# A change to a kernel

A Trainium2 kernel in raw Bass. Each change is traced through the code before it is run; then its result is given, and at the end why.

## The inputs

From the reference program:

~~~python
D_MODEL = 1024
BATCH = 1
SEQ = 512
DEPTH = 2
GRID_W = 64
CTX_LEN = 256
N_MIXERS = 4
MIX_CONV = 0
MIX_POOL = 1
MIX_MLA = 2
MIX_CHUNK = 3
BRANCH = D_MODEL
EPS = 1e-6
CONV_WIDTH = 31
POOL_WINDOWS = (2, 4, 8, 16)
POOL_GROUP = BRANCH // len(POOL_WINDOWS)
MLA_HEADS = D_MODEL // 128
MLA_NOPE = 128
MLA_ROPE = 64
MLA_V = 128
MLA_Q_RANK = 3 * D_MODEL // 8
MLA_KV_RANK = D_MODEL // 4
MLA_KVC = MLA_KV_RANK + MLA_ROPE
MLA_SCALE = (MLA_NOPE + MLA_ROPE) ** -0.5
ROPE_THETA = 10000.0
Q_BLOCK = 128
CHUNK = 128
CHUNK_GROUPS = 8
CHUNK_GC = BRANCH // CHUNK_GROUPS
N_MIXERS_2 = 2
FOURIER_GROUPS = 4
FOURIER_GROUP_DIM = D_MODEL // FOURIER_GROUPS
RET_HEADS = 4
RET_QK_DIM = D_MODEL // RET_HEADS
RET_V_DIM = 2 * RET_QK_DIM
RET_CHUNK = 128
ROPE_BASE = 10000.0
D_FF = -(-8 * D_MODEL // (3 * 256)) * 256
_drawn_inputs = setup_inputs
def setup_inputs(seed=0):
    out = dict(first_inputs(seed))
    for name, value in second_inputs(seed + 1).items():
        if name != "x":
            out[name + "_2"] = value
    return out
def setup_inputs(seed=0):
    import zlib
    import numpy as np
    out = dict(_drawn_inputs(seed))
    spreads = {}
    factors = {'norm_g': 3.66,
     'b_mod': 6.531,
     'cv_db': 8.0,
     'cv_ln_g': 8.0,
     'cv_ln_b': 24.666,
     'pl_scale': 6.11,
     'b_ada_2': 3.622,
     'norm_mix_g_2': 56.96,
     'norm_ffn_g_2': 7.585,
     'final_norm_g_2': 7.746,
     'b_ada_final_2': 4.284}
    for name, (base, spread) in spreads.items():
        noise = np.random.default_rng([zlib.crc32(name.encode()), seed]).standard_normal(out[name].shape)
        drawn = base * np.exp(spread * noise) if base else spread * noise
        out[name] = jnp.asarray(drawn.astype(out[name].dtype))
    for name, factor in factors.items():
        out[name] = (out[name] * factor).astype(out[name].dtype)
    return out
~~~

## The kernel

This version passes the check below. Parts that the changes do not touch are left out, as marked.

~~~python
from contextlib import ExitStack
import numpy as np
import concourse.bass as bass
from concourse import mybir
F32 = mybir.dt.float32
F32R = mybir.dt.float32r
ALU = mybir.AluOpType
ACT = mybir.ActivationFunctionType
P = 128
T = 512
D = 1024
DC = D // P
EPS = 1e-6
TAPS = 31
HALO = TAPS // 2
ROW = T + 2 * HALO
WINDOWS = (2, 4, 8, 16)
PAD = WINDOWS[-1] // 2
GROUPS = 4
GD = D // GROUPS
HEADS = 4
DK = D // HEADS
DV = 2 * DK
FF = -(-8 * D // (3 * 256)) * 256
FC = FF // P
PARTS = (8, 8, FC - 16)
SLOTS = 4
UNIT = 1024
MOD_COLS = 20 * DC
MOD_GROUPS = MOD_COLS // 4
MOD_1 = 12
V_C = 0
V_BIAS = V_C + 2 * DC
V_GAIN = V_BIAS + MOD_COLS
V_DW = V_GAIN + 7 * DC
V_DB = V_DW + TAPS * DC
V_LNG = V_DB + DC
V_LNB = V_LNG + DC
V_POOL = V_LNB + DC
V_COLS = V_POOL + DC
DVE_CHUNKS = ((0,), (2, 3), (4, 5), (6, 7))
# ... lines 42 to 48 stand in the diff
BY_VECTOR = 2
def due(j, first):
    upto = lambda j: 0 if j < first else min(j + 1, 2 * (j - first + 1))
    return range(upto(j - 1), upto(j))
def sums_before(m):
    return max(m - 1, 1)
def starts(parts):
    at, found = 0, {}
    for name, n in parts:
        found[name] = at
        at += n
    return found, at
def head_order(of):
    out = []
    for h in range(HEADS):
        out += [of("qk", h), of("v", h), of("sc", h)]
        if 0 < h < HEADS - 1:
            out.append(of("ro", h - 1))
        out += [of("g", h), of("av", h)]
    return out + [of("ro", HEADS - 2), of("ro", HEADS - 1)]
def both_ffn(layer, n_in, n_out):
    return [x for p, n in enumerate(PARTS)
            for x in ((f"in{layer}{p}", n_in(n)), (f"out{layer}{p}", n_out))]
U0, N_UNITS = starts(
    [("cv_ab", 16), ("cv_g", 8), ("cv_out", 8), ("pl_v", 8), ("pl_g", 8), ("pl_grp", 4), ("pl_out", 8),
     ("fr_2", 4), ("fr_out", 8)] + both_ffn(0, lambda n: 2 * n, 8)
    + head_order(lambda kind, h: (f"{kind}{h}", 0 if kind in ("sc", "av") else 4))
    + both_ffn(1, lambda n: 2 * n, 8))
R0, _ = starts(
    [("cv_ab", 16), ("cv_g", 8), ("cv_out", 8), ("pl_v", 8), ("pl_g", 8), ("pl_grp", 8), ("pl_out", 8),
     ("fr_1", 8), ("fr_2", 12), ("fr_out", 8)] + both_ffn(0, lambda n: 2 * n, 8)
# ... lines 80 to 83 left out
ffn_z = lambda layer: [(f"f{layer}{p}", n) for p, n in enumerate(PARTS)]
# ... lines 85 to 96 left out
STATS = ["n0", "cv", "n1", "n2", "n3", "n4"] + [f"h{h}" for h in range(HEADS)] + ["n5", "n6"]
ST = {name: i for i, name in enumerate(STATS)}
AHEAD = ('n2',)
XA0 = {s: DC * i for i, s in enumerate(AHEAD)}
SS0, _ = starts([x for s in STATS if s not in ("n0", "cv") for x in (
    [(s + "m", 3), (s, 4)] if s[0] == "h" else [(s, DC if s in AHEAD else DC - 1)])])
SQ0, _ = starts([(s, 4 if s[0] == "h" else DC) for s in STATS])
SPREAD = {s: i for i, s in enumerate(s for s in STATS if s != "n2")}
# ... lines 105 to 108 left out
def build_program(nc, t):
    with ExitStack() as ctx:
        sem = lambda name: ctx.enter_context(nc.semaphore(name))
        sb = lambda name, shape, dt=F32: ctx.enter_context(nc.sbuf_tensor(name, shape, dt))
# ... lines 113 to 119 left out
        sq = sb("sq", [P, T])
        ssum = sb("ssum", [P, T])
# ... lines 122 to 124 left out
        ones = sb("ones", [P, P])
        vec = sb("vec", [P, V_COLS])
# ... lines 127 to 175 left out
        ps = lambda name: ctx.enter_context(nc.psum_tensor(name, [P, T], F32))
        bank = [ps(f"bank{b}") for b in range(SLOTS)]
        ps_stat, ps_bc = ps("ps_stat"), ps("ps_bc")
        fr_bank = bank + [ps_bc, ps_stat] + bank[2:]
# ... lines 180 to 198 left out
        sq_ready, sum_step, sq_used = sem("sq_ready"), sem("sum_step"), sem("sq_used")
# ... lines 200 to 204 left out
        stat_done, std_ready, rstd_ready, bc_done, mean_done, centered, scaled = (
            sem(n) for n in ("stat_done", "std_ready", "rstd_ready", "bc_done", "mean_done", "centered", "scaled"))
# ... lines 207 to 224 left out
        def _(sp):
            def four(name, a, first, width=UNIT, i=0, per_u=SLOTS, per_a=SLOTS, fresh=False):
                for s in range(SLOTS):
                    if not fresh:
                        sp.wait_ge(lo_done, per_u * i + (U0[name] + s + 1 - SLOTS))
                    src = a[bass.ds(per_a * i + (first + s), 1)].rearrange("a p n -> p (a n)")
                    sp.dma_start(w_raw[:, s, 0:width], src).then_inc(raw_in[s], 16)
# ... lines 232 to 247 left out
            sp.dma_start(vec[:], t["vectors"]).then_inc(vec_in, 16)
# ... lines 249 to 280 left out
            four("pl_grp", t["pl_grp"], 0, width=2 * GD)
# ... lines 282 to 286 left out
            four("fr_2", t["dft_token"], 0, width=2 * TW)
            four(later("fr_out", 0), t["fr_out"], 0)
            mods(19)
            four(later("fr_out", 1), t["fr_out"], SLOTS)
# ... lines 291 to 294 left out
            def ffn(layer, g):
                first_in = 0
                for p, n in enumerate(PARTS):
                    with sp.Fori(0, n // 2) as i:
                        four(f"in{layer}{p}", t[f"ff_in{layer}"], first_in, i=i)
                        if layer == 0:
                            mods(g, i)
                    if layer == 0:
                        g += n // 2
                    first_in += 2 * n
                    src, first_out = (t[f"ff_out{layer}"], 8 * p) if n == 8 else (t[f"ff_tail{layer}"], 0)
                    with sp.Fori(0, 2) as i:
                        four(f"out{layer}{p}", src, first_out, width=n * P, i=i)
                        if layer == 0:
                            mods(g, i)
                    if layer == 0:
# ... lines 311 to 342 left out
        def _(pool):
            pool.memset(ident[:], 0.0)
            pool.memset(ones[:], 1.0)
# ... lines 346 to 379 left out
            def tap(k):
                product = (sq, diag)[(k - 1) % 2]
                if k < ACT_TAPS:
                    pool.wait_ge(pool_tap, k)
                    pool.tensor_scalar(product[:], cv_y[:, ROW + k:ROW + k + T],
                                       vec[:, V_DW + DC * k + 1:V_DW + DC * k + 2], None,
# ... lines 386 to 392 left out
            pool.tensor_scalar(cv_acc[:, 1, :], cv_y[:, ROW:ROW + T], vec[:, V_DW + 1:V_DW + 2],
                               vec[:, V_DB + 1:V_DB + 2], ALU.mult, ALU.add).then_inc(pool_tap, 1)
            for i in range(1, 4):
                y_and_lo_parts(i, 4 * i - 3)
            first = U0["cv_g"]
            for q in range(2):
                lo_part(first + SLOTS + 2 * q, 2 * q)
                lo_part(first + SLOTS + 2 * q + 1, 2 * q + 1)
# ... lines 401 to 404 left out
            first = U0["cv_out"]
            with pool.Fori(0, (U0["fr_2"] - first) // SLOTS) as i:
                for s in range(SLOTS):
                    lo_part(SLOTS * i + (first + s), s)
# ... lines 409 to 412 left out
            first = U0["fr_out"]
            with pool.Fori(0, (N_UNITS - first) // SLOTS) as i:
                for s in range(SLOTS):
                    lo_part(SLOTS * i + (first + s), s)
        @block.scalar
        def _(act):
# ... lines 419 to 425 left out
            def square(stat, c, src, i=0, per=0):
                if SS0[stat] + c:
                    act.wait_ge(sum_step, per * i + (SS0[stat] + c))
                if c == 0 and ST[stat]:
                    act.wait_ge(stat_done, i + ST[stat])
                act.activation(sq[:], src, ACT.Square).then_inc(sq_ready, 1)
            def load_table(function):
                act.activation(spare[:], eps[:], function)
            def std(stat, n):
                act.wait_ge(stat_done, stat + 1)
                act.wait_ge(const_ready, 1)
                act.activation(stdev[:], ps_stat[:, 0:4], ACT.Sqrt, bias=eps[:], scale=1.0 / n).then_inc(std_ready, 1)
            def norm(n):
                for c in range(DC):
                    act.wait_ge(m_ready, H0[n] + c + 1)
                    act.activation(h_hi[:, c, :], m_buf[:, c % 2, :], ACT.Identity,
                                   bias=mod[:, SHIFT[n] + c:SHIFT[n] + c + 1]).then_inc(hh_ready, 1)
            def hi(dst, q):
                act.activation(dst, z_buf[:, q, :], ACT.Copy).then_inc(zh_ready, 1)
            def shift_hi(n, scale):
                act.activation(sh[:, :, 0], mod[:, SHIFT[n]:SHIFT[n] + DC], ACT.Copy, scale=scale).then_inc(sh_hi, 1)
# ... lines 447 to 450 left out
            def out(name, stat, ahead=None, first=0, shift=None):
                for j in range(DC):
                    if stat is not None:
                        if j == 0:
                            load_table(ACT.Sqrt)
                        wait_left(act, name, j)
                        square(stat, j, x[:, j, :])
                    if ahead is not None:
                        if j == first and shift:
                            act.wait_ge(aff_ready, int(stat[1]))
                            shift_hi(int(stat[1]), shift)
                        scaled_hi(ahead, int(stat[1]), due(j, first))
                    if name != "pl_out" or j < SLOTS:
                        refill(name, j)
            act.wait_ge(const_ready, 1)
            act.wait_ge(vec_in, 16)
            act.activation(c_2[:], vec[:, V_C + DC:V_C + 2 * DC], ACT.Silu)
            act.activation(c_1[:], vec[:, V_C:V_C + DC], ACT.Silu).then_inc(c_ready, 1)
            load_table(ACT.Sqrt)
            for c in range(DC):
# ... lines 471 to 474 left out
                act.activation((sq, rb)[c % 2][:], x[:, c, :], ACT.Square).then_inc(sq_ready, 1)
            def first_mods(c):
                act.wait_ge(first_sum, 2 * c + 2)
                act.wait_ge(gain_ready, 1)
                act.activation(aff[:, c:c + 1], mraw[:, DC + c:DC + c + 1], ACT.Identity,
                               bias=mod[:, DC + c:DC + c + 1],
                               scale=vec[:, V_GAIN + c:V_GAIN + c + 1]).then_inc(first_mod, 1)
                act.activation(mod[:, c:c + 1], mraw[:, c:c + 1], ACT.Identity,
                               bias=vec[:, V_BIAS + c:V_BIAS + c + 1]).then_inc(first_mod, 1)
# ... lines 484 to 486 left out
            def first_h(c):
# ... lines 488 to 493 left out
                m = (ps_stat, ps_bc)[c % 2]
# ... lines 495 to 501 left out
            std(ST["n0"], D)
# ... lines 503 to 505 left out
            act.activation(rb[:], ps_bc[:], ACT.Copy).then_inc(rb_ready, 1)
# ... lines 507 to 525 left out
            def products(k, n):
                for m in range(k, k + n):
# ... lines 528 to 530 left out
                    act.activation((sq, diag)[(m - 1) % 2][:], cv_y[:, ROW + m:ROW + m + T], ACT.Copy,
                                   scale=vec[:, V_DW + DC * m + 1:V_DW + DC * m + 2]).then_inc(product_ready, 1)
# ... lines 533 to 544 left out
            for c in range(DC):
# ... lines 546 to 548 left out
                act.activation((sq, ssum)[c % 2][:], cv_acc[:, c, :], ACT.Square).then_inc(sq_ready, 1)
            std(ST["cv"], D)
# ... lines 551 to 553 left out
            for c in range(DC + 1):
                if c in (2, 5):
                    gate_tile(SLOTS + 2 + c // 3)
                if c < DC:
                    act.wait_ge(scaled, c + 1)
                    act.activation(cv_acc[:, c, :], cv_acc[:, c, :], ACT.Silu, bias=vec[:, V_LNB + c:V_LNB + c + 1],
                                   scale=vec[:, V_LNG + c:V_LNG + c + 1]).then_inc(ln_silu, 1)
# ... lines 561 to 564 left out
            std(ST["n1"], D)
            norm(1)
# ... lines 567 to 587 left out
            out("pl_out", "n2", ahead=f_hi, shift=float(T))
# ... lines 589 to 593 left out
            std(ST["n2"], D)
            act.wait_ge(rstd_ready, ST["n2"] + 1)
# ... lines 596 to 624 left out
            out("fr_out", "n3")
            std(ST["n3"], D)
            norm(3)
            def ffn(layer, stat):
                for p, n in enumerate(PARTS):
                    name = f"in{layer}{p}"
# ... lines 631 to 640 left out
                    out(f"out{layer}{p}", stat if p == len(PARTS) - 1 else None)
            ffn(0, "n4")
            std(ST["n4"], D)
            norm(4)
# ... lines 645 to 667 left out
            def head_squares(h, n):
                for j in range(4):
                    act.wait_ge(centered, 4 * h + (DC + 4 * n + j + 1))
                    square(f"h{n}", j, yh[:, j, :], h, SS0["h1"] - SS0["h0"])
# ... lines 672 to 677 left out
            def middle(h, n):
# ... lines 679 to 684 left out
                for half in range(2):
# ... lines 686 to 688 left out
                    if half == 0:
                        refill(f"qk{n + 1}", 2, h, UH)
                        std(h + ST[f"h{n}"], DV)
# ... lines 692 to 710 left out
            std(ST[f"h{h}"], DV)
# ... lines 712 to 721 left out
            for j in range(DC):
                wait_left(act, name, j)
                square("n5", j, x[:, j, :])
                if j % 2:
                    refill(name, j // 2)
            std(ST["n5"], D)
            norm(5)
            ffn(1, "n6")
            std(ST["n6"], D)
            for c in range(DC):
                act.wait_ge(m_ready, H0[6] + c + 1)
                act.activation(x[:, c, :], m_buf[:, c % 2, :], ACT.Identity,
                               bias=mod[:, SHIFT[6] + c:SHIFT[6] + c + 1]).then_inc(out_ready, 1)
        @block.vector
        def _(v):
            steps = {"mod": 0}
            def add_bias(a, n):
                v.wait_ge(msum_copied, -(-(a + n) // 4) - G_START)
                v.tensor_tensor(mod[:, a:a + n], mraw[:, a:a + n], vec[:, V_BIAS + a:V_BIAS + a + n],
                                ALU.add).then_inc(mod_step, 1)
                steps["mod"] += 1
            def prepare(n):
                add_bias(SHIFT[n], 2 * DC)
                v.wait_ge(mod_step, steps["mod"])
                v.scalar_tensor_tensor(aff[:], mod[:, SHIFT[n] + DC:SHIFT[n] + 2 * DC], 1.0,
                                       vec[:, V_GAIN + n * DC:V_GAIN + (n + 1) * DC], ALU.add,
                                       ALU.mult).then_inc(aff_ready, 1)
            def gate(n, j):
                c = SHIFT[n] + 2 * DC + j
                return mod[:, c:c + 1]
            def add_square(stat, c, i=0, per=0, per_sq=0):
# ... lines 753 to 763 stand in the diff
                v.wait_ge(sh_hi, SH[n])
                v.scalar_tensor_tensor(sh[:, :, 1], mod[:, SHIFT[n]:SHIFT[n] + DC], scale, sh[:, :, 0].bitcast(F32),
                                       ALU.mult, ALU.subtract).then_inc(sh_lo, 1)
            def scaled_lo(dst_hi, dst_lo, stat, chunks):
                for c in chunks:
                    v.wait_ge(xa_hi, XA0[stat] + c + 1)
                    v.scalar_tensor_tensor(dst_lo[:, c, :], x[:, c, :], aff[:, c:c + 1], dst_hi[:, c, :].bitcast(F32),
                                           ALU.mult, ALU.subtract).then_inc(xa_lo, 1)
            def inverse(stat):
# ... lines 773 to 780 stand in the diff
                for c in range(DC + 1):
                    if c < DC:
                        if c >= 2:
                            v.wait_ge(hl_ready if lo else out_ready, (H0[n] if lo else 0) + c - 1)
                        v.scalar_tensor_tensor(m_buf[:, c % 2, :], x[:, c, :], aff[:, c:c + 1], ps_bc[:],
                                               ALU.mult, ALU.mult).then_inc(m_ready, 1)
                    if c and lo:
                        v.wait_ge(hh_ready, H0[n] + c)
                        v.scalar_tensor_tensor(h_lo[:, c - 1, :], m_buf[:, (c - 1) % 2, :],
                                               mod[:, SHIFT[n] + c - 1:SHIFT[n] + c],
                                               h_hi[:, c - 1, :].bitcast(F32), ALU.add,
                                               ALU.subtract).then_inc(hl_ready, 1)
            def sum_mods(g, i=0):
                sum_blocks(g, range(SLOTS), i)
                end_mods(g, i)
            def sum_blocks(g, blocks, i=0):
                if g > G_START:
                    v.wait_ge(msum_copied, i + (g - G_START))
                for s in blocks:
                    v.wait_ge(mods_in[s], 16 * i + 16 * (g - G_START + 1))
                    v.tensor_tensor_reduce(out=mods_ring[:, s, :], in0=mods_ring[:, s, :], in1=c_all[:], scale=1.0,
                                           scalar=0.0, op0=ALU.mult, op1=ALU.add,
                                           accum_out=mtmp[:, s:s + 1]).then_inc(msum_step, 1)
            def end_mods(g, i=0):
                v.wait_ge(msum_step, SLOTS * i + SLOTS * (g - G_START + 1))
                dst = mraw[:, 4 * g:4 * g + 4] if isinstance(i, int) else mraw[:, bass.ds(4 * i + 4 * g, 4)]
                v.tensor_copy(dst, mtmp[:]).then_inc(msum_copied, 1)
            def c_diagonal(column):
                for k in range(DC):
                    v.tensor_scalar(c_diag[:, k * P:(k + 1) * P], ident[:], column(k), None,
                                    ALU.mult).then_inc(c_diag_ready, 1)
            def z_free(z, i=0, per=0):
                if not isinstance(i, int) or per * i + z >= 2:
                    v.wait_ge(zl_ready, per * i + (z - 1))
            def lo(dst, hi, z, q, i=0, per=0):
                v.wait_ge(zh_ready, per * i + (z + 1))
# ... lines 817 to 825 stand in the diff
                    else:
                        wait_unit(v, name, j // per_unit)
                    v.scalar_tensor_tensor(x[:, j, :], bank[j % SLOTS][:], gate(n, j), x[:, j, :],
                                           ALU.mult, ALU.add).then_inc(left[j % SLOTS], 1)
                    if stat is not None and j < (DC if ahead else DC - 1):
                        add_square(stat, j)
                    if ahead is not None:
                        if j == first and shift:
                            shift_lo(int(stat[1]), shift)
                        scaled_lo(*ahead, stat, due(j, first))
            def first_sums(c):
                for n in (2 * c, 2 * c + 1):
                    col = DC * (n % 2) + n // 2
                    v.wait_ge(first_in[n % FIRST_PLACES], 16 * (n // FIRST_PLACES + 1))
                    v.tensor_tensor_reduce(out=first_place(n), in0=first_place(n), in1=c_all[:], scale=1.0, scalar=0.0,
                                           op0=ALU.mult, op1=ALU.add,
                                           accum_out=mraw[:, col:col + 1]).then_inc(first_sum, 1)
            def first_m(c):
                v.wait_ge(first_mod, 2 * c + 1)
                v.scalar_tensor_tensor(m_buf[:, c % 2, :], x[:, c, :], aff[:, c:c + 1], ps_bc[:],
                                       ALU.mult, ALU.mult).then_inc(m_ready, 1)
            def first_lo(c):
                v.wait_ge(hh_ready, c + 1)
                h = h_hi[:, c, :].bitcast(F32)
                if c < BY_VECTOR:
                    v.scalar_tensor_tensor(h_lo[:, c, :], m_buf[:, c % 2, :], mod[:, c:c + 1], h, ALU.add,
                                           ALU.subtract).then_inc(hl_ready, 1)
                else:
                    v.tensor_tensor(h_lo[:, c, :], (ps_stat, ps_bc)[c % 2][:], h, ALU.subtract).then_inc(hl_ready, 1)
# ... lines 855 to 858 left out
            v.scalar_tensor_tensor(mod[:, DC:2 * DC], vec[:, V_BIAS + DC:V_BIAS + 2 * DC], 1.0,
                                   vec[:, V_GAIN:V_GAIN + DC], ALU.add, ALU.mult).then_inc(gain_ready, 1)
            for p in range(DC // 2):
# ... lines 862 to 864 left out
                v.tensor_tensor((ssum, diag)[p % 2][:], sq[:], rb[:], ALU.add).then_inc(x_sum, 1)
            inverse(ST["n0"])
# ... lines 867 to 877 left out
            sum_mods(G_START)
            acc = (ps_bc, ps_stat)
            def first_tap(q, c, k, bias=True):
                y, weight = cv_y[:, c * ROW + k:c * ROW + k + T], vec[:, V_DW + DC * k + c:V_DW + DC * k + c + 1]
                if bias:
                    v.tensor_scalar(acc[q][:], y, weight, vec[:, V_DB + c:V_DB + c + 1], ALU.mult,
# ... lines 884 to 886 left out
            def later_tap(q, c, k, out=None):
                if isinstance(k, int):
                    y, weight = cv_y[:, c * ROW + k:c * ROW + k + T], vec[:, V_DW + DC * k + c:V_DW + DC * k + c + 1]
                else:
                    y, weight = cv_y[:, bass.ds(k + c * ROW, T)], vec[:, bass.ds(DC * k + (V_DW + c), 1)]
                v.scalar_tensor_tensor(acc[q][:] if out is None else out, y, weight, acc[q][:], ALU.mult,
# ... lines 893 to 895 left out
            first_tap(1, 0, 1, bias=False)
            with v.Fori(1, TAPS // 2 - 1) as i:
                for q in range(2):
                    v.wait_ge(tap_done, 2 * i + (q - 1))
                    later_tap(q, 0, 2 * i + q)
            for k in range(TAPS - 3, TAPS):
                v.wait_ge(tap_done, k - 1)
                later_tap(k % 2, 0, k, cv_acc[:, 0, :] if k == TAPS - 2 else None)
            v.wait_ge(tap_done, TAPS)
            v.tensor_tensor(cv_acc[:, 0, :], acc[0][:], cv_acc[:, 0, :], ALU.add).then_inc(tap_done, 1)
            done = TAPS + 1
            for chunks in DVE_CHUNKS[1:]:
                first = PE_TAPS if chunks == DVE_CHUNKS[-1] else 0
                last = TAPS - 1
                v.wait_ge(y_ready, chunks[-1] + 1)
                for q, c in enumerate(chunks):
                    v.wait_ge(tap_done, done + (q - 1 if done > TAPS + 1 else 0))
                    first_tap(q, c, first)
                with v.Fori(first + 1, last) as k:
                    for q, c in enumerate(chunks):
                        v.wait_ge(tap_done, 2 * k + (done + q + 1 - 2 * (first + 1)))
                        later_tap(q, c, k)
                for q, c in enumerate(chunks):
                    v.wait_ge(tap_done, done + 2 * (last - first - 1) + q + 1)
                    later_tap(q, c, last, cv_acc[:, c, :])
                done += 2 * (TAPS - first)
            assert done == TAPS_LEFT, done
            v.wait_ge(pe_taps, 1)
# ... lines 924 to 931 stand in the diff
                    v.scalar_tensor_tensor(cv_acc[:, c, :], bank[2][:], -1.0 / D, cv_acc[:, c, :],
                                           ALU.mult, ALU.add).then_inc(centered, 1)
                if c >= 2 and c % 2 == 0:
                    v.wait_ge(sq_ready, SQ0["cv"] + c)
# ... lines 936 to 944 stand in the diff
                    v.tensor_tensor(cv_acc[:, c, :], cv_acc[:, c, :], ps_bc[:], ALU.mult).then_inc(scaled, 1)
                if 1 <= c <= DC:
                    n = c - 1
                    v.wait_ge(ln_silu, n + 1)
                    z_free(Z0["cv"] + n)
                    v.tensor_tensor(z_buf[:, n % 2, :], cv_acc[:, n, :], cv_g[:, n, :], ALU.mult).then_inc(z_ready, 1)
# ... lines 951 to 959 stand in the diff
            ws = 1
            sum_mods(10)
            sum_mods(11)
            add_bias(SHIFT[1] + 2 * DC, DC)
            v.wait_ge(hh_ready, 2 * DC)
            v.wait_ge(hl_ready, 2 * DC)
            c_diagonal(lambda k: c_2[:, k:k + 1])
            v.wait_ge(cnt_in, 16)
            for j in range(DC):
                w = WINDOWS[j // 2]
                wait_left(v, "pl_v", j)
                src, span, length = pl_v[:, j % 2, :], 1, T + 2 * PAD
                while span < w:
                    length -= span
                    dst = pl_s[:, span.bit_length() % 2, :]
                    v.tensor_tensor(dst[:, 0:length], src[:, 0:length], src[:, span:span + length],
                                    ALU.add).then_inc(win_step, 1)
                    ws += 1
                    v.wait_ge(win_step, ws)
                    src, span = dst, 2 * span
                first = PAD - w // 2
                z_free(Z0["pv"] + j)
                v.tensor_tensor(z_buf[:, j % 2, :], src[:, first:first + T], pl_cnt[:, j // 2, :],
                                ALU.mult).then_inc(win_step, 1)
                ws += 1
                v.wait_ge(win_step, ws)
                v.tensor_tensor(z_buf[:, j % 2, :], z_buf[:, j % 2, :], pl_v[:, j % 2, PAD:PAD + T],
# ... lines 987 to 989 left out
            for g in range(12, 16):
                sum_mods(g)
            prepare(2)
            for j in range(DC + 1):
                if j < DC:
# ... lines 995 to 997 left out
                    v.scalar_tensor_tensor(z_buf[:, j % 2, :], bank[j % SLOTS][:], vec[:, V_POOL + j:V_POOL + j + 1],
# ... lines 999 to 1005 left out
            out("pl_out", 1, "n2", g=16, upto=3, ahead=(f_hi, f_lo), shift=float(T))
            v.wait_ge(sh_done, SH[2])
            v.tensor_copy(sh_raw[:, 0:2 * GROUPS], ps_bc[:, 0:2 * GROUPS]).then_inc(sh_copied, 1)
            v.tensor_copy(sh_raw[0:1, 2 * GROUPS:4 * GROUPS],
                          ps_bc[0:1, 2 * GROUPS:4 * GROUPS]).then_inc(sh_copied, 1)
            v.wait_ge(sh_copied, SH[2] + 1)
            v.tensor_tensor(sh_sum[:, 0:GROUPS], sh_raw[:, 0:2 * GROUPS:2], sh_raw[:, 1:2 * GROUPS:2],
                            ALU.add).then_inc(sh_ready, 1)
            v.tensor_tensor(sh_sum[0:1, GROUPS:2 * GROUPS], sh_raw[0:1, 2 * GROUPS:4 * GROUPS:2],
                            sh_raw[0:1, 2 * GROUPS + 1:4 * GROUPS:2], ALU.add).then_inc(sh_ready, 1)
            inverse(ST["n2"])
            v.wait_ge(rstd_ready, ST["n2"] + 1)
            def both_halves(q, sine):
                half, back = slice(0, T // 2 + 1), slice(1, T // 2)
                v.scalar_tensor_tensor(z_buf[:, q, half], sine[:, half], sign[:, q:q + 1], s_buf[:, 0, half],
                                       ALU.mult, ALU.add)
                return v.scalar_tensor_tensor(z_buf[:, q, T - 1:T // 2:-1], sine[:, back], sign[:, 1 - q:2 - q],
                                              s_buf[:, 0, back], ALU.mult, ALU.add)
            add_bias(SHIFT[2] + 2 * DC, DC)
            for n in range(8):
                part = slice((n // 4) * T, (n // 4 + 1) * T)
                v.wait_ge(ab_ready, n + 1)
                v.scalar_tensor_tensor(ab_lo[:, n % 4, part], fr_bank[n][:], rstd[:, n % 4:n % 4 + 1],
                                       ab_hi[:, n % 4, part].bitcast(F32), ALU.mult,
                                       ALU.subtract).then_inc(left[n % SLOTS], 1)
            for k in range(GROUPS):
                v.wait_ge(tile_done, 8 + 3 * k + 3)
                wait_left(v, "fr_2", 3 * k)
                for q in range(2):
                    z_free(Z0["fr"] + 2 * k + q)
                    done = (z_ready, left[(3 * k + 2) % SLOTS])[q]
                    both_halves(q, bank[(3 * k + 2) % SLOTS]).then_inc(done, 1)
# ... lines 1038 to 1046 stand in the diff
                    with v.Fori(0, chunks // 2) as i:
                        if g is not None:
                            sum_mods(g, i)
                        for q in range(2):
                            wait_unit(v, name, 2 * q + 1, i)
                            wait_left(v, name, 2 * q, i)
                            z_free(z0 + q, i, 2)
                            v.tensor_tensor(z_buf[:, q, :], bank[2 * q + 1][:], s_buf[:, q, :],
                                            ALU.mult).then_inc(left[2 * q + 1], 1)
                            lo(at(f_lo, 2 * i + q), at(f_hi, 2 * i + q).bitcast(F32), z0 + q, q, i, 2)
                    if g is not None:
                        g += chunks // 2
                    if p == 0:
                        add_bias(SHIFT[n] + 2 * DC, DC)
                        v.wait_ge(mod_step, steps["mod"])
                    out(f"out{layer}{p}", n, stat if p == len(PARTS) - 1 else None, g=g)
                    if g is not None:
                        g += 2
            ffn(0, 3, "n4", g)
            norm(4, ST["n4"])
            add_bias(SHIFT[4] + 2 * DC, DC)
            SSH = SS0["h1"] - SS0["h0"]
            def rotary(half, h, n):
                b0, b1 = bank[2 * half], bank[2 * half + 1]
                z0 = Z0["qk0"] + 2 * half if n == 0 else Z0[f"{'qk'[half]}{n}"]
                zr = ZR0["qk0"] + 2 * half if n == 0 else ZR0[f"{'qk'[half]}{n}"]
                steps0 = 2 * half + 4 * n
                wait_unit(v, f"qk{n}", 2 * half + 1, h, UH)
# ... lines 1075 to 1115 left out
            def head_sum(h, n):
# ... lines 1117 to 1120 left out
                v.tensor_tensor(ssum[:], yh[:, 0, :], yh[:, 1, :], ALU.add).then_inc(sum_step, 1)
                for j in (2, 3):
                    v.wait_ge(sum_step, SSH * h + (ss + j - 1))
                    v.tensor_tensor(ssum[:], ssum[:], yh[:, j, :], ALU.add).then_inc(sum_step, 1)
            def head_center(h, n):
                v.wait_ge(mean_done, h + (n + 2))
                for j in range(4):
                    v.scalar_tensor_tensor(yh[:, j, :], ps_bc[:], -1.0 / DV, yh[:, j, :],
# ... lines 1129 to 1136 left out
            def head_result(h, n, y_hi, y_lo):
                z0 = Z0[f"y{n}"]
                v.wait_ge(bc_done, h + (SPREAD[f"h{n}"] + 1))
                for j in range(5):
                    if j < 4:
                        v.wait_ge(scaled, 4 * h + (DC + 4 * n + j + 1))
                        z_free(z0 + j, h, ZH)
                        v.tensor_tensor(z_buf[:, j % 2, :], yh[:, j, :], ps_bc[:], ALU.mult).then_inc(z_ready, 1)
# ... lines 1145 to 1152 left out
            def middle(h, n):
# ... lines 1154 to 1157 left out
                inverse(h + ST[f"h{n}"])
# ... lines 1159 to 1172 left out
            inverse(ST[f"h{h}"])
# ... lines 1174 to 1178 left out
            norm(5, ST["n5"])
            ffn(1, 5, "n6")
            norm(6, ST["n6"], lo=False)
        @block.tensor
        def _(pe):
# ... lines 1184 to 1196 left out
                             k == 0, k == chunks - 1)
            def four_tiles(name, first, a_hi, a_lo, chunks=DC, i=0, ready=None, together=SLOTS, upto=None):
                done = (upto or chunks // 2) if ready else 0
                for s0 in range(0, SLOTS, together):
                    for k in range(done):
                        w = slice(k * P, (k + 1) * P)
                        ready[0](k)
                        for s in range(s0, s0 + together):
                            if k == 0:
                                unit_ready(name, first + s, i)
                                bank_ready(name, first + s, i)
                            pe.matmul(bank[s][:], w_hi[:, s, w], a_hi[:, k, :], start=k == 0, stop=False)
                            pe.matmul(bank[s][:], w_lo[:, s, w], a_hi[:, k, :], start=False, stop=False)
                        ready[1](k)
                        for s in range(s0, s0 + together):
                            pe.matmul(bank[s][:], w_hi[:, s, w], a_lo[:, k, :], start=False, stop=k == chunks - 1)
                for s in range(SLOTS):
                    if not ready:
                        unit_ready(name, first + s, i)
                        bank_ready(name, first + s, i)
                    for k in range(done, chunks):
                        if ready and s == 0:
                            ready[0](k)
                            ready[1](k)
                        last = tile(s, k, a_hi, a_lo, chunks)
                    last.then_inc(unit_used, 1)
            def h_part(n):
# ... lines 1224 to 1232 stand in the diff
                                     start=start and j == 0, stop=stop and j == 3)
                return last
            def stat(name, i=0, per=0):
                if name in AHEAD or name[0] == "h":
                    pe.wait_ge(sum_step, per * i + (SS0[name] + (4 if name[0] == "h" else DC)))
                    columns(ssum, True, True).then_inc(stat_done, 1)
# ... lines 1239 to 1247 stand in the diff
                    last = pe.matmul(ps_bc[:, j * P:(j + 1) * P], rstd[:, j:j + 1].to_broadcast([P, P]), ident[:],
                                     start=True, stop=True)
                last.then_inc(bc_done, 1)
            def mean(n):
                pe.wait_ge(sum_step, n)
                pe.matmul(ps_bc[:], ones[:], ssum[:], start=True, stop=True).then_inc(mean_done, 1)
            def out(name, a_hi, a_lo, ready, together=SLOTS):
                four_tiles(name, 0, a_hi, a_lo, ready=ready, together=together)
                four_tiles(name, SLOTS, a_hi, a_lo)
            def spread_c(n):
                for k in range(DC):
                    pe.wait_ge(c_diag_ready, DC * n + k + 1)
                    last = pe.matmul(c_all[:, k * P:(k + 1) * P], ones[:], c_diag[:, k * P:(k + 1) * P],
                                     start=True, stop=True)
                last.then_inc(c_all_done, 1)
            pe.wait_ge(const_ready, 1)
            spread_c(0)
            for p in range(DC // 2):
                pe.wait_ge(x_sum, p + 1)
                last = p == DC // 2 - 1
                columns((ssum, diag)[p % 2], p == 0, last).then_inc(stat_done if last else x_used, 1)
            pe.wait_ge(vec_in, 16)
            keep_busy(BUSY["std"], bank[0])
            spread(ST["n0"])
            keep_busy(BUSY["first norm"], bank[0])
            four_tiles("cv_ab", 0, h_hi, h_lo, ready=h_part(0), upto=DC - 2)
            with pe.Fori(1, 4) as i:
# ... lines 1275 to 1289 left out
            for c in (0, 2, 3, 4, 5, 1, 6, 7):
# ... lines 1291 to 1294 left out
                last = pe.matmul(bank[2][:], ones[:], cv_acc[:, c, :], start=c == 0, stop=c == DC - 1)
# ... lines 1296 to 1299 left out
            between = {5: lambda: pair_columns(0), 8: lambda: pair_columns(1), 11: lambda: pair_columns(2),
                       14: lambda: pair_columns(3), 19: lambda: spread(ST["cv"])}
# ... lines 1302 to 1314 left out
            spread(ST["n1"])
            keep_busy(BUSY["norm"], ps_stat)
# ... lines 1317 to 1335 left out
            for cols, at_ in ((slice(0, P), ps_bc[:, 0:2 * GROUPS]), (slice(P, P + 1), ps_bc[0:1, 2 * GROUPS:4 * GROUPS])):
# ... lines 1337 to 1342 left out
            for k in range(DC):
                pe.wait_ge(xa_lo, XA0["n2"] + k + 1)
                gg, c = k % 4 // 2, k % 2
                for tok in range(4):
# ... lines 1347 to 1351 left out
                    if k == 4 and tok == 1:
                        pe.wait_ge(std_ready, ST["n2"] + 1)
# ... lines 1354 to 1358 left out
                if k == 1:
                    stat("n2")
# ... lines 1361 to 1377 left out
            out("fr_out", f_hi, f_lo, z_part("fr"), together=2)
            stat("n3")
            spread(ST["n3"])
            keep_busy(BUSY["norm"], ps_stat)
            def ffn(layer, n):
                for p, chunks in enumerate(PARTS):
                    name = f"in{layer}{p}"
# ... lines 1385 to 1388 left out
                    four_tiles(f"out{layer}{p}", 0, f_hi, f_lo, chunks, ready=z_part(f"f{layer}{p}"),
                               together=2)
                    four_tiles(f"out{layer}{p}", SLOTS, f_hi, f_lo, chunks)
            ffn(0, 3)
            stat("n4")
            spread(ST["n4"])
            keep_busy(BUSY["norm"], ps_stat)
# ... lines 1396 to 1491 left out
            def middle(h, n):
# ... lines 1493 to 1499 left out
                spread(h + ST[f"h{n}"])
# ... lines 1501 to 1516 left out
            spread(ST[f"h{h}"])
# ... lines 1518 to 1535 left out
            spread(ST["n5"])
            keep_busy(BUSY["norm"], ps_stat)
            ffn(1, 5)
            stat("n6")
            spread(ST["n6"])
# ... lines 1541 to 1546 left out
def layout(a):
# ... lines 1548 to 1557 left out
    first = w[:2 * DC].reshape(2, DC, P, D).transpose(1, 0, 2, 3).reshape(-1, P, D)
    out["w_mods"] = np.concatenate([first, w[2 * DC:]])
# ... lines 1560 to 1575 left out
    out["fr_out"] = tiles_of(a["w_fourier_out_2"][0][order])
    for layer in range(2):
        gate_up = tiles_of(a["w_ffn_in_2"][layer])
        out[f"ff_in{layer}"] = gate_up.reshape(2, FC, P, D).transpose(1, 0, 2, 3).reshape(2 * FC, P, D)
        w = a["w_ffn_out_2"][layer]
        out[f"ff_out{layer}"] = np.concatenate([tiles_of(w[:8 * P]), tiles_of(w[8 * P:16 * P])])
        out[f"ff_tail{layer}"] = tiles_of(w[16 * P:])
# ... lines 1583 to 1628 left out
~~~

## The check

Each version is built for the chip and then run in the instruction-level simulator with its race detector on. The run must end, and the outputs must be finite and agree with the reference within bounds. A version can fail by a data race, a semaphore race, a deadlock, NaN or inf, wrong values, a read of memory that it has not written, or a refusal by the build. The simulator fills memory that was never written with NaN and refuses most reads of bytes that still belong to an earlier tile.

## Change 1, to the kernel above

~~~diff
--- before.py
+++ after.py
@@ -42,7 +42,7 @@
 PE_TAPS = 18
 TAPS_APART = 16
 ACT_TAPS = 13
-BUSY = {"std": 1, "norm": 2, "conv": 6, "squares": 3, "layer norm": 4, "first norm": 4}
+BUSY = {"std": 1, "last square": 1, "norm": 2, "conv": 6, "squares": 3, "layer norm": 4, "first norm": 4}
 SHIFT = [3 * DC * n for n in range(7)]
 G_START = 4
 FIRST_PLACES = 10
@@ -753,11 +753,12 @@
                 v.wait_ge(sq_ready, per_sq * i + (SQ0[stat] + c + 1))
                 if SS0[stat] + c:
                     v.wait_ge(sum_step, per * i + (SS0[stat] + c))
-                so_far = ps_stat if stat in AHEAD else ssum
+                so_far = ps_stat if stat in AHEAD else ssum if stat[0] == "h" else ps_bc
                 if c == 0:
                     v.tensor_copy(so_far[:], sq[:]).then_inc(sum_step, 1)
                 else:
-                    v.tensor_tensor((so_far if c < DC - 1 else ssum)[:], so_far[:], sq[:],
+                    last = DC - 1 if stat in AHEAD else DC - 2
+                    v.tensor_tensor((so_far if c < last else ssum)[:], so_far[:], sq[:],
                                     ALU.add).then_inc(sum_step, 1)
             def shift_lo(n, scale):
                 v.wait_ge(aff_ready, n)
@@ -773,8 +774,6 @@
                 v.wait_ge(std_ready, stat + 1)
                 v.reciprocal(rstd[:], stdev[:]).then_inc(rstd_ready, 1)
             def norm(n, stat, lo=True):
-                if STATS[stat] not in AHEAD:
-                    prepare(n)
                 inverse(stat)
                 v.wait_ge(aff_ready, n)
                 v.wait_ge(bc_done, SPREAD[STATS[stat]] + 1)
@@ -817,9 +816,11 @@
                 v.tensor_tensor(dst, z_buf[:, q, :], hi, ALU.subtract).then_inc(zl_ready, 1)
             def out(name, n, stat, per_unit=1, g=None, upto=2, ahead=None, first=0, shift=None):
                 for j in range(DC):
-                    if g is not None and j < upto:
-                        sum_mods(g + j)
-                    if ahead is not None and j == first and stat != "n2":
+                    if g is not None and j < 2 * upto:
+                        sum_blocks(g + j // 2, (2 * (j % 2), 2 * (j % 2) + 1))
+                        if j % 2:
+                            end_mods(g + j // 2)
+                    if stat is not None and ahead is None and j == DC - 2:
                         prepare(int(stat[1]))
                     if per_unit == 2 and j % 2 == 0:
                         v.wait_ge(first_half, j // 2 + 1)
@@ -924,8 +925,7 @@
             for q, c in enumerate(DVE_CHUNKS[-1]):
                 v.wait_ge(tap_done, done + q - 1)
                 v.tensor_tensor(cv_acc[:, c, :], bank[q][:], cv_acc[:, c, :], ALU.add).then_inc(tap_done, 1)
-            sum_mods(5)
-            add_bias(SHIFT[0] + 2 * DC, DC)
+            sum_blocks(5, (0,))
             v.wait_ge(mean_done, 1)
             for c in range(DC + 1):
                 if c < DC:
@@ -936,9 +936,9 @@
                     if c > 2:
                         v.wait_ge(sq_used, c // 2 - 1)
                     v.tensor_tensor(diag[:], sq[:], ssum[:], ALU.add).then_inc(pair_sum, 1)
-            sum_blocks(6, (0, 1))
+            sum_blocks(5, (1, 2))
             inverse(ST["cv"])
-            sum_blocks(6, (2,))
+            sum_blocks(5, (3,))
             v.wait_ge(bc_done, SPREAD["cv"] + 1)
             for c in range(DC + 2):
                 if c < DC:
@@ -951,9 +951,10 @@
                 if c >= 2:
                     n = c - 2
                     lo(f_lo[:, n, :], f_hi[:, n, :].bitcast(F32), Z0["cv"] + n, n % 2)
+            end_mods(5)
+            add_bias(SHIFT[0] + 2 * DC, DC)
             v.wait_ge(mod_step, steps["mod"])
-            sum_blocks(6, (3,))
-            end_mods(6)
+            sum_mods(6)
             out("cv_out", 0, "n1", g=7, upto=3)
             norm(1, ST["n1"])
             v.memset(pl_v[:], 0.0).then_inc(win_step, 1)
@@ -1038,9 +1039,10 @@
                 for q in range(2):
                     lo(f_lo[:, 2 * k + q, :], f_hi[:, 2 * k + q, :].bitcast(F32), Z0["fr"] + 2 * k + q, q)
             v.wait_ge(mod_step, steps["mod"])
-            out("fr_out", 2, "n3", g=19, upto=4)
+            out("fr_out", 2, "n3", g=19, upto=3)
+            norm(3, ST["n3"])
+            sum_mods(22)
             g = 23
-            norm(3, ST["n3"])
             def ffn(layer, n, stat, g=None):
                 for p, chunks in enumerate(PARTS):
                     name, z0 = f"in{layer}{p}", Z0[f"f{layer}{p}"]
@@ -1224,9 +1226,9 @@
                 return (lambda k: pe.wait_ge(hh_ready, H0[n] + k + 1)), (lambda k: pe.wait_ge(hl_ready, H0[n] + k + 1))
             def z_part(name):
                 return (lambda k: pe.wait_ge(zh_ready, Z0[name] + k + 1)), (lambda k: pe.wait_ge(zl_ready, Z0[name] + k + 1))
-            def keep_busy(n, out):
+            def keep_busy(n, out, width=T):
                 for _ in range(n):
-                    pe.matmul(out[:], ones[:], vec[:, 0:T], start=True, stop=True)
+                    pe.matmul(out[:, 0:width], ones[:], vec[:, 0:width], start=True, stop=True)
             def columns(src, start, stop):
                 for j in range(4):
                     last = pe.matmul(ps_stat[:, j:j + 1], src[:, j * P:(j + 1) * P], ones[:, 0:1],
@@ -1239,9 +1241,10 @@
                     return
                 pe.wait_ge(sum_step, SS0[name] + DC - 1)
                 columns(ssum, True, False)
+                keep_busy(BUSY["last square"], ps_bc, T // 2)
                 pe.wait_ge(sq_ready, SQ0[name] + DC)
                 columns(sq, False, True).then_inc(stat_done, 1)
-                keep_busy(BUSY["std"], ps_bc)
+                keep_busy(BUSY["std"], ps_bc, 3 * P)
             def spread(s):
                 pe.wait_ge(rstd_ready, s + 1)
                 for j in range(4):
~~~

### Trace

1. The hunks, in order.
 - `BUSY` gains "last square".
 - `add_square`: the running sum for n1, n3, n4, n5, n6 moves from `ssum` to PSUM `ps_bc`, and the step that lands in `ssum` becomes c=6 (`DC - 2`). For n2 it stays c=7, with the sum in `ps_stat`.
 - `norm` loses `prepare(n)`.
 - `out`: modulation groups are summed in half-groups over j < 2*upto, and `prepare` runs at j=6.
 - The cv section: group 5 is split into blocks (0), (1,2), (3), with `end_mods(5)` and `add_bias` after the loop and group 6 after that.
 - `fr_out`: upto 4 becomes 3, and group 22 moves behind `norm(3)`.
 - PE: `keep_busy` takes a width, and `stat` issues dummy matmuls on `ps_bc` between the two `columns` calls.

2. `add_square` operands. At c=0 it is `tensor_copy(ps_bc, sq)`. At c=1..5 it is `tensor_tensor(ps_bc, ps_bc, sq)`. At c=6 the output is `ssum` with inputs `ps_bc` and `sq`. Each instruction has at most one PSUM tensor input; the Trainium skill's PSUM page says a second one would read as zeros, and there is none. PSUM writes are fp32. `out` calls it only for j < DC-1 = 7, so c=7 is not reached without `ahead`. The c=6 result is therefore the full partial sum of seven squares, and PE adds the eighth from `sq`. The arithmetic is intact. For a stat beginning with "h" the sum stays in `ssum`.

3. Does PE overwrite `ps_bc` while VectorE still reads it? `stat` waits `sum_step, SS0[name] + DC - 1`, so 7 increments for this stat (c=0..6). The seventh is the c=6 instruction, the last reader of `ps_bc`. The new `keep_busy(BUSY["last square"], ps_bc, T // 2)` follows that wait on the same queue. No later VectorE access to `ps_bc` comes before `bc_done`, which `spread` raises on its last matmul after every dummy one. Closed by the `sum_step` wait.

4. Does the c=0 write meet an older PE or ScalarE access to `ps_bc`?
 - n1: `scaled` readings are chained through `ln_silu`, which VectorE waits on. The tile that `out` waits for comes after `spread(ST["cv"])` on PE, and matmuls complete in program order.
 - n3: `fr_bank[4]` is `ps_bc`. VectorE waits `ab_ready` n+1 before its own read, then `left` is raised, and a `fr_out` tile is later on PE than those matmuls.
 - n4, n6: the previous user is `norm`, whose `m_buf` write feeds `hh_ready`, waited on by VectorE. PE's `keep_busy(BUSY["norm"], ps_stat)` uses another bank.
 - n5: the head code's last `ps_bc` reading goes through `z_ready` and `lo`. PE lines 1518 to 1535 are left out, and nothing printed puts a matmul on `ps_bc` there.
 The ffn and `fr_out` matmuls go to `bank[s]`, so no PE write shares the bank with the running sum.

5. The open accumulation group in `ps_stat`: `columns(ssum, True, False)`, dummy matmuls, `columns(sq, False, True)`. The dummies carry start=True but in `ps_bc`. The Trainium skill's PSUM page confines a first matmul's clearing to its own 2 KiB bank, so the `ps_stat` bits survive. Widths 256 and 384 stay inside `vec` and within one bank, and `spread` rewrites all 512 columns with start=True.

6. `sq` and `ssum` reuse: `square` waits `SS0+c` before overwriting `sq`, and at c=0 `stat_done`. `ssum` is now written once, at c=6, later than before. PE's previous reading of it ended with the previous `stat_done`, which gates the c=0 square, which VectorE awaits through `sq_ready`. Ordered.

7. Does every `norm` still get its `prepare`? n1 through `cv_out`, n3 through `fr_out`, n4 through `out02`, n6 through `out12` all pass stat with ahead None, so j=6 calls `prepare(int(stat[1]))`. n2 keeps its explicit `prepare(2)`. n5's call lies in lines 1174 to 1178; `out` supports `per_unit == 2`, which the printed calls never use, so that branch exists for the n5 stage. `aff_ready` counts 1 to 6 in order, matching `wait_ge(aff_ready, n)`.

8. `prepare` waits on counts that VectorE itself makes, so a late group would hang.
 - n1: SHIFT 24, end 40, group count 10, needs `msum_copied` 6: groups 4..9. Groups 7, 8, 9 end at j=1, 3, 5. Met at j=6.
 - n3: end 88, 22 groups, needs 18: groups 4..21. Groups 19, 20, 21 end at j=5. Met without 22.
 - n4: end 112, 28 groups, needs 24; groups 23..26 come in part 0 and 27, 28 in `out00`. Met.
 - n6: end 160, needs 36; total 40 groups minus 4. Met.

9. The write of `aff` at j=6: does it hit a reader of the old one? The old readers are `norm(n-1)`, closed by `hh_ready`, and for n3 ScalarE's `scaled_hi`, closed by the `xa_hi` wait. The `mod` columns written, for n1 24..39, are disjoint from the gate columns 16..23 still being read.

10. Group 5: `sum_blocks(5, ...)` needs `msum_copied` 1 from `sum_mods(G_START)`. `end_mods(5)` needs `msum_step` 8: four blocks of group 4 and four of group 5. `add_bias(16, 8)` needs 6-4 = 2, present after `end_mods(5)`. `wait_ge(mod_step, steps["mod"])` then precedes the first `gate(0, j)`. `sum_mods(6)` needs 2 and starts after that. The first Fori trip, `sum_mods(23, 0)`, needs 19: groups 4..22, with 22 summed just before.

11. Can SP's queue deadlock on later sums? `mods` itself is left out, but a ring refill must follow the previous group's sums.
 - `mods(19)` stands after `fr_out` 0; group 18 ends at `pl_out` j=5, whose weights are earlier on SP.
 - `mods(20)` needs group 19, done at `fr_out` j=1, with first-half tiles only.
 - `mods(23)` needs group 22, which needs `norm(3)` and no further weights.
 - `mods(6)` and `mods(10)` have left-out positions. If `mods(6)` stood ahead of `cv_g` weights that the cv statistics need, block 3 of group 5 would come too late. Nothing printed settles this.

12. Weighing: the printed lines show no fault. The riskiest new access is PE's dummy matmul into `ps_bc` right after VectorE's running sum, closed by `pe.wait_ge(sum_step, SS0[name] + DC - 1)`. The remaining doubt is a hang over the unseen SP order in the cv stage. The forecast is a pass.

Verdict before the run: it passes the check (chance of passing: 80 in 100).

### Result

The version passed the check. It also gave the right result on a Trainium2 chip.

## Why change 1 passed

A near version failed with a data race:

~~~text
RaceCondition: Single-core race (core 0)
WRITE(ps_bc) without proper synchronization with prior op READ(ps_bc) which is DVE instruction #937, but this WRITE is only synchronized with DVE instructions through #934.
Prior Instruction I-5126 : DVE TensorScalarPtr out=[dt.float32@yh_set+1536:[[2048, 128], [1, 512]]] in=[dt.float32@ps_bc_set:[[512, 128], [1, 512]], -0.001953125, dt.float32@yh_set+1536:[[2048, 128], [1, 512]]] op0=AluOpType.mult reverse0=False op1=AluOpType.add reverse1=False apply_transpose=False is_tensor_scalar_addr=False is_scalar_tensor_tensor=True is_tensor_tensor_scan=False negate_second_output=False  update:S[centered]++1
[cut]
~~~

From that version to this one:

~~~diff
--- before.py
+++ after.py
@@ -754,5 +754,5 @@
                 if SS0[stat] + c:
                     v.wait_ge(sum_step, per * i + (SS0[stat] + c))
-                so_far = ps_stat if stat in AHEAD else ps_bc
+                so_far = ps_stat if stat in AHEAD else ssum if stat[0] == "h" else ps_bc
                 if c == 0:
                     v.tensor_copy(so_far[:], sq[:]).then_inc(sum_step, 1)
~~~

The change moves the running sum of squares from `ssum` to `ps_bc` for n1, n3, n4, n5 and n6. It could most easily have broken on the head statistics, which share `add_square`; the line that keeps them right is `so_far = ps_stat if stat in AHEAD else ssum if stat[0] == "h" else ps_bc`.

The near version lacks the `"h"` case. `head_center` reads `ps_bc` four times, j = 0 to 3. ScalarE may square tile 0 once the first of these has raised `centered`, and that `sq_ready` releases `v.tensor_copy(so_far[:], sq[:])`. The message names the read at `yh_set+1536`, which is j = 3 (3 × 512), as #937, with the write ordered only through #934, likely j = 0. The writing instruction is cut, but the one line that differs redirects only the operands of `add_square`, and a bound of #934 fits its c = 0 copy.

With that copy as the writer, the message gives the deciding rule: VectorE's queue order does not order one compute instruction's write after an earlier one's read. The VectorE page says the like only for read-after-write.

With `ssum`, the copy follows `v.wait_ge(mean_done, h + (n + 2))`, so PE's reading of `ssum` has ended. For the layer statistics, older `ps_bc` readers finish before `out` begins, for n4 and n6 through `hh_ready`; PE's dummy matmuls follow `pe.wait_ge(sum_step, SS0[name] + DC - 1)`.

The trace in hindsight. Steps 3 and 4 decide it: all readers of `ps_bc` have finished on both sides of the new sum. Step 2 records that "the sum stays in `ssum`" for heads, yet does not ask why, so the race at `head_center` was not met. Step 12 names PE's dummy matmul as riskiest instead; it is closed as stated. Step 9 lists the old readers of `aff` without VectorE's own `scaled_lo`. The counts 6, 18, 24 and 36 in step 8 and 8 and 19 in step 10 recount correctly.

Step 4 for n1 and n5, step 7 for n5 and step 11 for `mods(6)` rest on left-out lines; step 7's n5 call is a guess. The result settles step 11's doubt: no hang.

To carry over. When a running sum in a shared helper moves to another PSUM bank, check for each caller that its first write waits on the last earlier reader of that bank, even one on the same engine, and not on the first of several reads.
